# A change to a kernel

A Trainium2 kernel in Tile. Each change is traced through the code before it is run; then its result is given, and at the end why.

## The inputs

From the reference program:

~~~python
D_MODEL = 1024
BATCH = 1
SEQ = 1024
DEPTH = 2
DEC_BATCH = 1
DEC_SEQ = 1024
PAST_LEN = 128
N_EVEN = (DEPTH + 1) // 2
N_ODD = DEPTH // 2
EPS = 1e-5
D_SSD = D_MODEL
SSD_HEAD_DIM = 64
SSD_HEADS = D_SSD // SSD_HEAD_DIM
SSD_GROUPS = 2
SSD_STATE = 64
SSD_CHUNK = 128
D_CONV = 5
CONV_CH = D_SSD + 2 * SSD_GROUPS * SSD_STATE
D_ATT = D_MODEL
DA_HEAD_DIM = 64
DA_HEADS = D_ATT // (2 * DA_HEAD_DIM)
Q_BLOCK = 128
N_BUCKETS = 32
MAX_DISTANCE = 128
IN_AB = D_SSD + CONV_CH + 2 * SSD_HEADS + 4 * D_ATT
D_AB = D_SSD + D_ATT
D_S5 = D_MODEL
S5_GROUP = 16
S5_GROUPS = D_S5 // S5_GROUP
S5_STATE = 64
IN_C = 2 * D_S5
kernel_name = 'hybrid_ssd_diffattn_s5_encoder'
_first_inputs = setup_inputs
_narrow_inputs = setup_inputs
~~~

The reference program's inputs, by name, type and shape:

~~~text
x_prompt: float32 [1, 1024, 1024]
x_sample: float32 [1, 1024, 1024]
norm_w: float32 [2, 1024]
final_norm_w: float32 [1024]
rel_bias: float32 [32, 8]
w_in_ab: float32 [1, 1024, 6432]
conv_w: float32 [1, 5, 1280]
conv_b: float32 [1, 1280]
ssd_dt_bias: float32 [1, 2, 16]
ssd_A_log: float32 [1, 2, 16]
ssd_D: float32 [1, 16]
ssd_norm_w: float32 [1, 1024]
diff_lambda: float32 [1, 4, 64]
diff_subln_w: float32 [1, 128]
w_out_ab: float32 [1, 2048, 1024]
w_in_c: float32 [1, 1024, 2048]
s5_lambda_re: float32 [1, 2, 64, 64]
s5_lambda_im: float32 [1, 2, 64, 64]
s5_log_dt: float32 [1, 2, 64]
s5_B_re: float32 [1, 64, 64, 16]
s5_B_im: float32 [1, 64, 64, 16]
s5_C_re: float32 [1, 2, 64, 16, 64]
s5_C_im: float32 [1, 2, 64, 16, 64]
s5_D: float32 [1, 1024]
w_glu: float32 [1, 1024, 1024]
b_glu: float32 [1, 1024]
w_out_c: float32 [1, 1024, 1024]
~~~

## The kernel

This version passes the check below. Parts that the changes do not touch are left out, as marked.

~~~python
import math
from contextlib import ExitStack, contextmanager
import numpy as np
import concourse.bass as bass
import concourse.bacc as bacc
import concourse.tile as tile
from concourse import mybir
from concourse.bass_utils import run_bass_kernel_spmd
from concourse.masks import make_identity
F32 = mybir.dt.float32
F32R = mybir.dt.float32r
BF16 = mybir.dt.bfloat16
I32 = mybir.dt.int32
AF = mybir.ActivationFunctionType
AL = mybir.AluOpType
# ... lines 16 to 18 left out
S = 1024
D = 1024
NT = 8
H_SSD = 16
# ... lines 23 to 32 stand in the diff
BUCKET_EDGES = (8, 12, 16, 23, 32, 46, 64, 91)
def bucket_onehot():
    rel = np.arange(-1023, 1024)
    n = np.abs(rel)
# ... lines 37 to 40 left out
    return oh
class Kern:
    def __init__(self, ctx, tc, ins, outs):
        self.ctx, self.tc, self.nc = ctx, tc, tc.nc
# ... lines 45 to 50 stand in the diff
        self.ap_ = ctx.enter_context(tc.tile_pool(name="actp", bufs=1))
        self.io = ctx.enter_context(tc.tile_pool(name="io", bufs=1))
        self.ps = ctx.enter_context(tc.tile_pool(name="ps", bufs=1, space=PSUM))
    def nm(self, p):
        self.n += 1
        return f"{p}_{self.n}"
# ... lines 57 to 60 left out
    def psq(self):
        return self.ps.tile([128, 512], F32, tag="q", name=self.nm("q"), bufs=3)
# ... lines 63 to 66 left out
    def psd(self):
        t = self.cur["ps"]
        return self.ps.tile([128, 512], F32, tag=t, name=self.nm(t), bufs=2)
    @contextmanager
    def stream(self, vec, pool=None, bufs=0):
        old = getattr(self, "cur", None)
        self.cur = dict(ps="tr" if vec else "dn", px="v" if vec else "p", ev=(pool, bufs))
        if vec:
            with self.tc.high_priority(offset=VPRIO):
                yield
        else:
            yield
        self.cur = old
    def dma(self, out, in_):
        self.nc.sync.dma_start(out=out, in_=in_)
    def mm(self, out, l, r, start, stop):
        self.nc.tensor.matmul(out, lhsT=l, rhs=r, start=start, stop=stop)
    def tt(self, out, a, b, op, eng=None):
        (eng or self.nc.vector).tensor_tensor(out=out, in0=a, in1=b, op=op)
    def stt(self, out, a, sc, b, op0, op1):
        self.nc.vector.scalar_tensor_tensor(out=out, in0=a, scalar=sc, in1=b, op0=op0, op1=op1)
    def ts(self, out, a, s1, op0, s2=None, op1=None):
        if op1 is None:
            self.nc.vector.tensor_scalar(out=out, in0=a, scalar1=s1, scalar2=None, op0=op0)
        else:
            self.nc.vector.tensor_scalar(out=out, in0=a, scalar1=s1, scalar2=s2, op0=op0, op1=op1)
    def act(self, out, in_, func=AF.Copy, **kw):
        self.nc.scalar.activation(out=out, in_=in_, func=func, **kw)
    def tp(self, out, in_, n=128):
        self.nc.tensor.transpose(out, in_, self.ident[:n, :n])
    C4 = dict(ab=2, E=3, G=2, x=2, y=4)
    def c4(self, sp, tag, shape=(128, 1024)):
# ... lines 99 to 104 left out
    def rsqrt(self, pool, src, n, mul, add, extra=None, tag="rs", fast=False):
        nc = self.nc
        tag = self.cur["px"] + tag
        x = pool.tile([128, n], F32, tag=tag + "x", name=self.nm("rsx"), bufs=2)
        i_ = pool.tile([128, n], I32, tag=tag + "i", name=self.nm("rsi"), bufs=2)
        y = pool.tile([128, n], F32, tag=tag + "y", name=self.nm("rsy"), bufs=2)
        u = pool.tile([128, n], F32, tag=tag + "u", name=self.nm("rsu"), bufs=2)
        if extra is None:
            self.ts(x, src, mul, AL.mult, add, AL.add)
        else:
            self.stt(x, src, mul, extra, AL.mult, AL.add)
        self.ts(i_, x.bitcast(I32), 1, AL.logical_shift_right)
        self.ts(y.bitcast(I32), i_, -1, AL.mult, 0x5F3759DF, AL.add)
        if not fast:
            g = nc.gpsimd
            for _ in range(3):
                self.tt(u, y, y, AL.mult, g)
                self.tt(u, u, x, AL.mult, g)
                g.tensor_scalar(out=u, in0=u, scalar1=-0.5, scalar2=1.5, op0=AL.mult, op1=AL.add)
                self.tt(y, y, u, AL.mult, g)
            return y
        self.ts(x, x, -0.5, AL.mult)
        for _ in range(3):
            if n == 1:
                self.stt(u, y, x, y, AL.mult, AL.mult)
            else:
                self.tt(u, y, y, AL.mult)
                self.tt(u, u, x, AL.mult)
            self.stt(y, u, 1.5, y, AL.add, AL.mult)
        return y
    def setup(self):
# ... lines 136 to 150 left out
        with nc.allow_non_contiguous_dma(reason="small"):
            for t in range(5):
                self.dma(self.cw[:, :, t], i["conv_w"][0, t].rearrange("(b p) -> p b", p=128))
            self.nw = self.ct([128, 2, 8], "nw")
            for l in range(2):
                self.dma(self.nw[:, l, :], i["norm_w"][l].rearrange("(b p) -> p b", p=128))
# ... lines 157 to 160 left out
        self.ts(self.cw, self.cw, 0.5, AL.mult)
        self.ts(self.cb, self.cb, 0.5, AL.mult)
        self.subw = self.ct([128, 128], "subw")
        self.dma(self.subw, i["diff_subln_w"][0:1, :].to_broadcast([128, 128]))
        self.ts(self.subw, self.subw, 0.5 * (1.0 - (0.8 - 0.6 * math.exp(0.0))), AL.mult)
        self.dtb = self.ct([128, 32], "dtb")
        self.dma(self.dtb, i["ssd_dt_bias"].rearrange("o d h -> o (d h)").to_broadcast([128, 32]))
        self.An = self.ct([128, 32], "An")
        self.dma(self.An, i["ssd_A_log"].rearrange("o d h -> o (d h)").to_broadcast([128, 32]))
        self.act(self.An, self.An, AF.Exp)
        self.ts(self.An, self.An, -1.0, AL.mult)
        self.Dk = self.ct([128, 16], "Dk")
        self.dma(self.Dk, i["ssd_D"].to_broadcast([128, 16]))
        with self.tc.tile_pool(name="lam", bufs=1) as p:
            lq = p.tile([128, 4, 64], F32, tag="lq", name="lq")
            self.dma(lq, i["diff_lambda"].rearrange("o a b -> o (a b)").to_broadcast([128, 256]))
# ... lines 177 to 183 left out
            self.stt(self.nlam, sm[:, 1:2], -li, sm[:, 0:1], AL.add, AL.subtract)
    def setup_bias(self, pool):
# ... lines 186 to 196 left out
        self.dma(bd, bh)
        self.tsk = []
        for h in range(8):
# ... lines 200 to 205 stand in the diff
            raw = self.wp.tile([128, 512], F32, tag="raw", name=self.nm("raw"), bufs=WR)
            self.dma(raw, w[k0 + k * 128:k0 + k * 128 + 128, c0:c0 + 512])
            h = self.wp.tile([128, 512], F32R, tag="whl", name=self.nm("wh"), bufs=WB)
# ... lines 209 to 211 left out
            hi.append(h)
            lo.append(l)
        return hi, lo
    def slots(self):
        return [[None, None], [None, None]]
    def slot(self):
        return tuple(self.ap_.tile([128, 4, 512], F32R, tag="act", name=self.nm("ac"), bufs=8)
                     for _ in range(2))
    def load_half(self, sl, th, hf):
        for kq in range(2):
            a = self.slot()
            for n, part in enumerate(a):
                self.dma(part.bitcast(F32), th[n, hf][4 * kq:4 * kq + 4].rearrange("k p t -> p k t"))
            sl[kq][hf] = a
    def load_slots(self, th):
        sl = self.slots()
        for hf in range(2):
            self.load_half(sl, th, hf)
        return sl
    def store_T(self, th, t, kq, hl):
        c = slice((t % 4) * 128, (t % 4) * 128 + 128)
        for n in range(2):
            self.dma(th[n, t // 4][4 * kq:4 * kq + 4, :, c].rearrange("k p t -> p k t"), hl[n].bitcast(F32))
    def store_split(self, src, th, t, kq, scale=1.0, wcol=None):
        hl = [self.ev(F32R).rearrange("p (k t) -> p k t", t=128) for _ in range(2)]
        self.tr_split2(src, hl[0], hl[1], slice(0, 128), scale, wcol)
        self.store_T(th, t, kq, hl)
    def mm_fm(self, out, sl, w, cb, hf):
        hi, lo = w
        c = slice(cb * 128, cb * 128 + 128)
        for k in range(8):
            ah, al = sl[k // 4][hf]
# ... lines 244 to 247 left out
    def mm_tm(self, out, sl, w, t):
        hi, lo = w
        c = slice((t % 4) * 128, (t % 4) * 128 + 128)
        for k in range(8):
            ah, al = sl[k // 4][t // 4]
# ... lines 253 to 256 left out
    def tr_split(self, src, kq, hi, lo, cols):
        p = self.pst().rearrange("p (k t) -> p k t", t=128)
        for k in range(4):
            self.tp(p[:, k, :], src[:, (kq * 4 + k) * 128:(kq * 4 + k) * 128 + 128])
        self.split(p, hi[:, :, cols], lo[:, :, cols])
    def split(self, p, hi, lo, scale=1.0):
        self.act(hi, p, AF.Copy, scale=scale)
        if scale == 1.0:
# ... lines 265 to 272 stand in the diff
    def tr_split2(self, src, hi, lo, cols, scale=1.0, wcol=None):
        p = self.psd().rearrange("p (k t) -> p k t", t=128)
        for k in range(4):
            self.tp(p[:, k, :], src[:, k * 128:k * 128 + 128])
        if wcol is None:
            self.split(p, hi[:, :, cols], lo[:, :, cols], scale)
        else:
            for k in range(4):
# ... lines 281 to 320 stand in the diff
    def silu2(self, p, out):
        th = self.ev()
        self.act(th, p, AF.Tanh, scale=0.5)
        self.stt(out, th, 1.0, p, AL.add, AL.mult)
    def scratch(self, s):
        d = {}
        for h in range(8):
            d["qq", h] = self.dt_([2, 128, 1024], f"qq{s}_{h}")
            d["ql", h] = self.dt_([128, 1024], f"ql{s}_{h}")
            d["kk", h] = self.dt_([2, 128, 1024], f"kk{s}_{h}")
        for nb in range(2):
            for n in ("vh", "vl", "g", "z"):
                d[n, nb] = self.dt_([8, 128, 512], f"{n}{s}_{nb}")
        for b in range(11):
            d["xr", b] = self.dt_([128, 1024], f"xr{s}_{b}")
        for a in range(2):
            d["u", a] = self.dt_([1024, 512], f"u{s}_{a}")
            d["zc", a] = self.dt_([1024, 512], f"zc{s}_{a}")
        for nb in range(2):
# ... lines 340 to 346 stand in the diff
            d["hb", c] = self.dt_([128, 512], f"hb{s}_{c}")
        for t in range(8):
            d["x1a", t] = self.dt_([128, 1024], f"x1a{s}_{t}")
        x1 = self.dt_([1024, 1024], f"x1{s}")
        d["x1"] = x1
        for t in range(8):
            d["x1", t] = x1[t * 128:t * 128 + 128, :]
        d["h"] = [self.dt_([1024, 512], f"h{s}_{q}") for q in range(2)]
        return d
    def proj_fm(self, s, sl, d):
        w = self.i["w_in_ab"][0]
        for blk in (2, 0, 1):
            ww = self.load_w(w, X0 + blk * 512)
            for hf in range(2):
                for cb in range(4 if blk < 2 else 3):
                    b = blk * 4 + cb
                    p = self.psd()
                    self.mm_fm(p, sl, ww, cb, hf)
                    n = 128 if b < 10 else 32
# ... lines 366 to 372 stand in the diff
        for b in (8, 9, 0, 1, 2, 3, 4, 5, 6, 7):
            xr = self.c4(sp, "ab", (128, 1028))
            self.nc.gpsimd.memset(xr[:, 0:2], 0.0)
# ... lines 376 to 378 left out
            self.ts(a, xr[:, 0:1024], self.cw[:, b, 0:1], AL.mult, self.cb[:, b:b + 1], AL.add)
            for t in range(1, 5):
                self.stt(a, xr[:, t:t + 1024], self.cw[:, b, t:t + 1], a, AL.mult, AL.add)
            th = xr[:, 0:1024]
            self.act(th, a, AF.Tanh)
# ... lines 384 to 389 left out
            self.stt(o, th, 1.0, a, AL.add, AL.mult)
            if b != 9:
                for q in range(2):
                    p = self.pst().rearrange("p (k t) -> p k t", t=128)
                    for k in range(4):
                        c = (q * 4 + k) * 128
                        self.tp(p[:, k, :], o[:, c:c + 128])
                    self.act(oT[:, q * 4:q * 4 + 4, :], p)
                if b < 8:
                    self.dma(d["xs", b].rearrange("c p e -> p c e"), oT)
            yield 7.0
    def proj_qk(self, s, sl, d):
        w = self.i["w_in_ab"][0]
        for which, c0 in (("q", Q0), ("k", K0)):
            for blk in range(2):
                ww = self.load_w(w, c0 + blk * 512)
                for cb in range(4):
                    h = blk * 4 + cb
                    for hf in range(2):
                        p = self.psd()
                        self.mm_fm(p, sl, ww, cb, hf)
                        hi, lo = self.ev(F32R), self.ev(F32R)
                        self.split(p, hi, lo, -0.125 if which == "q" else 1.0)
                        c = slice(hf * 512, hf * 512 + 512)
                        hb, lb = hi.bitcast(F32), lo.bitcast(F32)
                        if which == "q":
                            for m in range(2):
                                for r in range(2):
                                    self.dma(d["qq", h][m, r * 64:r * 64 + 64, c], hb[m * 64:m * 64 + 64])
                            self.dma(d["ql", h][:, c], lb)
                        else:
                            self.dma(d["kk", h][0, 0:64, c], hb[0:64])
                            self.dma(d["kk", h][1, 64:128, c], hb[64:128])
# ... lines 423 to 429 stand in the diff
            for t in range(8):
                p = self.psd()
                self.mm_tm(p, sl, ww, t)
                if which == "v":
                    hi, lo = self.ev(F32R), self.ev(F32R)
                    self.split(p, hi, lo)
                    self.dma(d["vh", nb][t], hi.bitcast(F32))
                    self.dma(d["vl", nb][t], lo.bitcast(F32))
                else:
                    o = self.ev()
                    self.silu2(p, o)
                    if which == "g":
                        o4 = o.rearrange("p (h e) -> p h e", e=128)
# ... lines 443 to 449 stand in the diff
        def t(n, shape=SH):
            return sp.tile(list(shape), F32, tag="dt_" + n, name=self.nm(n), bufs=1)
        p = self.pst()
        for c in range(8):
            self.tp(p[:, c * 32:c * 32 + 32], x["dtT"][:, c * 128:c * 128 + 128], 32)
# ... lines 455 to 458 left out
        for dr in range(2):
            self.tt(xb[:, dr], p[:, 0:256].rearrange("p (c d h) -> p d c h", d=2, h=16)[:, dr],
                    self.dtb[:, dr * 16:dr * 16 + 16].unsqueeze(1).to_broadcast([128, 8, 16]), AL.add)
# ... lines 462 to 464 left out
        self.stt(ef, xf, -1.0, xf, AL.mult, AL.max)
        self.act(ef, ef, AF.Exp, scale=-1.0)
        self.ts(uf, ef, 2.0, AL.add)
# ... lines 468 to 470 left out
        self.ts(vf, uf, 1.0 / 17.0, AL.mult)
        for k in (15, 13, 11, 9, 7, 5, 3):
            self.stt(vf, vf, 1.0 / k, uf, AL.add, AL.mult)
        self.stt(vf, vf, 1.0, ef, AL.add, AL.mult)
        self.ts(vf, vf, 2.0, AL.mult)
        dt, a = t("dt"), t("a")
        self.stt(fl(dt), xf, 0.0, vf, AL.max, AL.add)
        for dr in range(2):
            self.tt(a[:, dr], dt[:, dr],
                    self.An[:, dr * 16:dr * 16 + 16].unsqueeze(1).to_broadcast([128, 8, 16]), AL.mult)
# ... lines 481 to 491 left out
        for dr in range(2):
            self.tp(p[:, dr * 128:dr * 128 + 128], acs[:, dr].rearrange("p c h -> p (c h)"))
# ... lines 494 to 519 left out
    def ssd(self, s, x, d, sp):
# ... lines 521 to 537 left out
        self.pending = None
        for c in range(8):
# ... lines 540 to 542 left out
            for g in range(2):
# ... lines 544 to 559 left out
                P = sp.tile([128, 2, 128], F32, tag="P", name=self.nm("P"), bufs=1)
# ... lines 561 to 563 left out
                for dr in range(2):
                    gt = self.c4(sp, "G", (128, 8, 128))
                    self.tt(gt, P[:, dr, :].unsqueeze(1).to_broadcast([128, 8, 128]),
                            B4(x["dt"][:, dr, c, hs], 128), AL.mult, nc.gpsimd)
                    G.append(gt)
                self.tt(G[0], G[0], G[1], AL.add, nc.gpsimd)
                self.tt(E, E, G[0], AL.mult)
                M.append(E)
                yield 7.0
# ... lines 573 to 579 left out
            for dr, Hs in ((0, Hf), (1, Hbc)):
                if Hs is None:
                    continue
                t = y if first else self.c4(sp, "y", (128, 16, 64))
                for g in range(2):
                    gr = slice(64 * g, 64 * g + 64)
                    hs = slice(8 * g, 8 * g + 8)
                    yo = self.psq()
# ... lines 588 to 595 left out
            for g in range(2):
                yd = self.psq()
                for h in range(8):
                    self.mm(yd[:, h * 64:h * 64 + 64], M[g][:, h, :], xc[:, 8 * g + h, :], True, True)
                hs = slice(8 * g, 8 * g + 8)
# ... lines 601 to 609 left out
                    self.tt(Hn, Hn, pv, AL.add)
                Hf = Hn
            zt = self.c4(sp, "y", (128, 2, 512))
            for nb in range(2):
# ... lines 614 to 625 stand in the diff
            hl = [sp.tile([128, 4, 128], F32R, tag="yhl", name=self.nm("yhl"), bufs=2) for _ in range(2)]
            pt = self.pst().rearrange("p (k t) -> p k t", t=128)
            for k in range(4):
                self.tp(pt[:, k, :], yf[:, (kq * 4 + k) * 128:(kq * 4 + k) * 128 + 128])
            for k in range(4):
                wc = self.snw[:, kq * 4 + k:kq * 4 + k + 1]
                self.act(hl[0][:, k, :], pt[:, k, :], AF.Copy, scale=wc)
                self.stt(hl[1][:, k, :], pt[:, k, :], wc, hl[0][:, k, :].bitcast(F32), AL.mult, AL.subtract)
            self.store_T(ys, c, kq, hl)
        yield
    def head(self, s, h, d, hp):
        nc = self.nc
        nb, hc = h // 4, slice((h % 4) * 128, (h % 4) * 128 + 128)
# ... lines 639 to 643 left out
        V = {}
        for n in ("vh", "vl"):
            for q in range(2):
                v = hp.tile([128, 4, 128], F32R, tag="V", name=self.nm("V"), bufs=4)
                self.dma(v.bitcast(F32), d[n, nb][q * 4:q * 4 + 4, :, hc].rearrange("k p e -> p k e"))
                V[n, q] = v
        s0 = hp.tile([128, 8], F32, tag="s0", name=self.nm("s0"), bufs=2)
        for half in range(2):
# ... lines 652 to 656 left out
            self.dma(Tb, bass.AP(tensor=tk.tensor, offset=tk.offset + 127 + w0, ap=[[TOPL - 1, 128], [1, 1408]]))
            self.dma(gt, d["g", nb][half * 4:half * 4 + 4, :, hc].rearrange("k p e -> p k e"))
            for blk in range(2):
                b = half * 2 + blk
                qc = slice(b * 256, b * 256 + 256)
                Q = []
                for m in range(2):
                    q = hp.tile([128, 256], F32R, tag=f"Q{m}", name=self.nm("Q"), bufs=2)
                    self.dma(q.bitcast(F32), d["qq", h][m, :, qc])
                    Q.append(q)
# ... lines 667 to 672 left out
                for t2 in range(2):
                    t = b * 2 + t2
                    cq = slice(t2 * 128, t2 * 128 + 128)
                    E = []
                    st = hp.tile([128, 8], F32, tag="st", name=self.nm("st"), bufs=4)
                    for m in (1, 0):
# ... lines 679 to 692 left out
                        E.append(e)
                    e1, e0 = E
                    nc.vector.reciprocal(out=st[:, 5:6], in_=st[:, 4:5])
                    self.stt(st[:, 4:5], s0[:, t:t + 1], self.nlam, st[:, 5:6], AL.mult, AL.mult)
# ... lines 697 to 699 left out
                    else:
                        self.stt(e0, e1, st[:, 4:5], e0, AL.mult, AL.add)
# ... lines 702 to 705 left out
                    yield 5.0
                pv = self.psv()
                for kt in range(8):
                    q, k4 = kt // 4, kt % 4
                    vh, vl = V["vh", q][:, k4, :], V["vl", q][:, k4, :]
# ... lines 711 to 717 left out
                for t2 in range(2):
                    self.tp(po[:, t2 * 128:t2 * 128 + 128], oT[:, t2 * 128:t2 * 128 + 128])
                for t2 in range(2):
                    self.sumsq(po[:, t2 * 128:t2 * 128 + 128], ssq[:, blk * 2 + t2:blk * 2 + t2 + 1])
# ... lines 722 to 724 left out
                yield 1.0
            self.pending = self.head_out(d["ya"], h, half, oall, ssq, s0, gt, hp)
    def head_out(self, ya, h, half, oall, ssq, s0, gt, hp):
        s2 = hp.tile([128, 4], F32, tag="s2", name=self.nm("s2"), bufs=2)
        sh = s0[:, half * 4:half * 4 + 4]
        self.stt(s2, sh, EPS, sh, AL.mult, AL.mult)
        r = self.rsqrt(hp, ssq, 4, 1.0 / 128.0, None, extra=s2, tag="hr", fast=HFAST)
        self.tt(oall, oall, r.unsqueeze(2).to_broadcast([128, 4, 128]), AL.mult)
        self.tt(oall, oall, gt, AL.mult)
        yield
        py = self.psv()
        for t4 in range(4):
            self.tp(py[:, t4 * 128:t4 * 128 + 128], oall[:, t4, :])
        yh, yl = (o.rearrange("p a b -> p (a b)").bitcast(F32R) for o in (oall, gt))
        self.split(py, yh, yl)
        self.dma(ya[0, half][h], yh.bitcast(F32))
        self.dma(ya[1, half][h], yl.bitcast(F32))
# ... lines 742 to 777 stand in the diff
            return p.tile(list(shape), dt, tag="m_" + n, name=self.nm(n), bufs=bufs)
        def by_pair(src_ps, dst):
            for gp in range(2):
# ... lines 781 to 785 left out
        for n in ("re", "im"):
# ... lines 787 to 789 left out
            self.tp(pp[0:64, 0:128], raw)
# ... lines 791 to 794 left out
        self.dma(ldt, i["s5_log_dt"].rearrange("o d g -> o (d g)").to_broadcast([128, 128]))
        st = t("st", (128, 2, 32))
        for gp in range(2):
            r = slice(64 * gp, 64 * gp + 64)
# ... lines 799 to 804 left out
        mag, th, r, n = v(), v(), v(), v()
        self.tt(mag, lr, st, AL.mult)
        self.act(mag, mag, AF.Exp)
        self.tt(th, li, st, AL.mult)
        MG = 12582912.0
        self.ts(n, th, 1.0 / (2 * math.pi), AL.mult, MG, AL.add)
        self.ts(n, n, -MG, AL.add)
# ... lines 812 to 814 left out
        self.stt(r, n, -c1, th, AL.mult, AL.add)
        self.stt(r, n, -c2, r, AL.mult, AL.add)
        self.stt(r, n, -c3, r, AL.mult, AL.add)
        self.ts(r, r, 0.25, AL.mult)
        q2, sn, cs = v(), v(), v()
        self.tt(q2, r, r, AL.mult)
        def poly(out, co):
            self.ts(out, q2, co[0], AL.mult)
            for c in co[1:]:
                self.stt(out, out, c, q2, AL.add, AL.mult)
        poly(sn, [-1 / 39916800.0, 1 / 362880.0, -1 / 5040.0, 1 / 120.0, -1 / 6.0])
        self.stt(sn, sn, 1.0, r, AL.add, AL.mult)
        poly(cs, [-1 / 3628800.0, 1 / 40320.0, -1 / 720.0, 1 / 24.0, -0.5])
        self.ts(cs, cs, 1.0, AL.add)
        for _ in range(2):
# ... lines 830 to 924 left out
        for q in range(32 // NP):
            pr = slice(q * NP, q * NP + NP)
            G, Hm = {}, {}
            for dr in range(2):
# ... lines 929 to 947 left out
                cv = [Ct[n][:, dr, pr, :].unsqueeze(2).to_broadcast([128, NP, 9, 16]) for n in ("re", "im")]
# ... lines 949 to 956 left out
            for k_ in range(NP):
                pg = q * NP + k_
                pp = self.pst()
                for x in range(4):
                    self.tp(pp[:, x * 128:x * 128 + 128],
# ... lines 962 to 969 left out
            yield 8.0
            for qq in range(NP // 2):
                pk_ = self.pst()
                for j in range(4):
                    k_, gp = 2 * qq + j // 2, j % 2
                    rr = slice(64 * gp, 64 * gp + 64)
# ... lines 976 to 988 left out
                self.stt(m, eye, Dc[:, qi:qi + 1], m, AL.mult, AL.add)
# ... lines 990 to 992 left out
        for a in range(2):
            for gp in range(2):
                for tt in range(8):
# ... lines 996 to 1003 stand in the diff
                p = self.psd()
                self.mm_tm(p, sl, ww, t)
                o = self.ev()
                rows = slice(t * 128, t * 128 + 128)
                if blk < 2:
                    self.act(o, p)
                    self.dma(d["u", blk][rows], o)
# ... lines 1011 to 1017 stand in the diff
            r = self.ev()
            self.dma(r, d["u", a].rearrange("(c t) f -> t c f", t=8)[t])
            self.nc.vector.tensor_copy(out=u[:, :, t, :], in_=r.rearrange("p (g c) -> p g c", c=16))
        U = u.rearrange("p g t c -> p g (t c)")
        for q in range(8):
            p = self.pst()
            for k in range(4):
                self.tp(p[:, k * 128:k * 128 + 128], U[:, 4 * q + k, :])
            self.act(U[:, 4 * q:4 * q + 4, :].rearrange("p g x -> p (g x)"), p)
            yield 0.5
        return U
    def s5_state(self, s, a, U, sp):
# ... lines 1030 to 1033 left out
        for gi in range(16):
# ... lines 1035 to 1038 left out
            p = self.psq().rearrange("p (x c) -> p x c", c=128)
# ... lines 1040 to 1045 left out
            yield 1.0
        ta = [sp.tile([128, 2, 2, 16], F32, tag=f"ta{dr}", name=self.nm("ta"), bufs=1) for dr in range(2)]
        for c in range(1, 128):
            for dr in range(2):
# ... lines 1050 to 1052 left out
                self.tt(tb, old.unsqueeze(1).to_broadcast([128, 2, 2, 16]), self.a8[:, a, dr], AL.mult)
                self.tt(new, new, tb[:, 0], AL.add)
                self.tt(new, new, tb[:, 1, ::-1, :], AL.add)
            if c % 4 == 3:
                yield 3.0
        return X
    def s5_out(self, s, a, U, X, d, sp):
        hrow = d["h"][a].rearrange("(c t) f -> c t f", t=8)
        for q in range(2):
            hb = {}
            for q4 in range(2):
                ps = [self.psq(), self.psq()]
                for k in range(4):
# ... lines 1066 to 1071 left out
                    for gp in range(2):
                        rr = slice(64 * gp, 64 * gp + 64)
# ... lines 1074 to 1079 left out
                for gp in range(2):
                    p = ps[gp]
                    w, h = self.ev(), self.ev()
                    self.act(w, p, AF.Square)
                    self.ts(w, w, 0.044715, AL.mult, 1.0, AL.add)
                    self.tt(w, w, p, AL.mult)
                    self.act(w, w, AF.Tanh, scale=math.sqrt(2.0 / math.pi))
                    self.stt(h, w, 1.0, p, AL.add, AL.mult)
# ... lines 1088 to 1090 left out
                yield 4.3
            for gp in range(2):
                kf = a * 4 + gp * 2 + q
                for hf in range(2):
                    p = self.pst()
                    for t4 in range(4):
                        for q4 in range(2):
                            self.mm(p[64 * q4:64 * q4 + 64, t4 * 128:t4 * 128 + 128], hb[gp, q4][:, hf * 4 + t4, :],
                                    self.ident, True, True)
                    hl = [self.ev(F32R), self.ev(F32R)]
                    self.split(p, hl[0], hl[1], 0.5)
# ... lines 1102 to 1134 stand in the diff
        fw = []
        for nb in range(2):
            c = slice(nb * 512, nb * 512 + 512)
            ww = self.load_w(self.i["w_out_c"][0], nb * 512)
            if nb == 1:
                for x in range(2):
                    fw.append(self.ev())
                    self.dma(fw[x], self.i["final_norm_w"][x * 512:x * 512 + 512].unsqueeze(0)
                             .to_broadcast([128, 512]))
            for t in range(8):
                p = self.psd()
                self.mm_tm(p, sl, ww, t)
                x2 = self.ev()
                self.dma(x2, rows[t][:, c])
                self.tt(x2, p, x2, AL.add)
                self.sumsq(x2, ss[:, t, nb:nb + 1])
                if nb == 0:
                    self.dma(d["x2", 0][t], x2)
                else:
                    sm = self.small(1)
                    self.tt(sm, ss[:, t, 0:1], ss[:, t, 1:2], AL.add, self.nc.gpsimd)
                    r = self.rsqrt(self.io, sm, 1, 1.0 / D, EPS, fast=s == 1)
                    x0 = self.ev()
                    self.dma(x0, d["x2", 0][t])
# ... lines 1159 to 1165 stand in the diff
            try:
                next(g)
            except StopIteration as e:
                return e.value
    @staticmethod
    def drain(g):
        for _ in g:
            pass
    def run(self):
        tc = self.tc
        self.setup()
        xs = [self.i["x_prompt"][0], self.i["x_sample"][0]]
# ... lines 1178 to 1201 stand in the diff
                f(sp)
        def ST(sp):
# ... lines 1204 to 1211 stand in the diff
                self.drain(self.conv(s, d[s], sp, x))
                self.ssd_dt(x, d[s], sp)
                self.drain(self.ssd(s, x, d[s], sp))
            return f
        def HH(s):
            def f(sp):
                self.pending = None
                for h in range(8):
                    self.drain(self.head(s, h, d[s], sp))
# ... lines 1221 to 1223 left out
        def S5(s):
            def f(sp):
                for a in range(2):
                    g = self.s5_in(s, a, d[s], sp)
                    U = self.result(g)
# ... lines 1229 to 1253 stand in the diff
            for i, sh in enumerate(out_shapes)]
    with tile.TileContext(nc, schedule_with_timeline_sim=True) as tc:
        with ExitStack() as ctx:
            k = Kern(ctx, tc, ins, [o[0] for o in outs])
            k.run()
    return k
def kernel(**inputs):
# ... lines 1261 to 1263 left out
    build(nc, [(n, a.shape) for n, a in arrays.items()], [(1, S, D), (1, S, D)])
# ... lines 1265 to 1267 left out
~~~

## The check

Each version is built for the chip and then run in the instruction-level simulator with its race detector on. The run must end, and the outputs must be finite and agree with the reference within bounds. A version can fail by a data race, a semaphore race, a deadlock, NaN or inf, wrong values, a read of memory that it has not written, or a refusal by the build. The simulator fills memory that was never written with NaN and refuses most reads of bytes that still belong to an earlier tile. Tile gives a tile its slot at its first write; tiles of one tag take their slots in the order in which the code first writes them, while other ready work may be reordered; a deadlock over slots is found when the kernel is built. The race detector takes semaphore waits and drains, with what follows from them, as order. Queue order serves between TensorE's matmuls and transposes, except in the row-tile case below; on another engine it does not order a compute instruction's write after an earlier compute instruction's read, whatever the distance. It also counts as data races, when nothing orders them, two engines on one PSUM bank and 32-partition quadrant, reads included; two matmuls from different row tiles of one tiling mode into one bank and quadrant; and two Pool instructions in which different Q7 cores both read or both write the same 16 partitions, the cores being counted from each operand's start partition. A wait on an engine's compute instruction covers its earlier compute instructions. Most reads of SBUF or PSUM bytes last written under another tensor's name are refused, padding included.

## Change 1, to the kernel above

~~~diff
--- before.py
+++ after.py
@@ -23,10 +23,9 @@
 H_ATT = 8
 EPS = 1e-5
 VPRIO = 1000000
-EVD, EVG, EVS = 5, 14, 7
+EVD, EVS = 5, 7
 EB, ACOMB = 4, 2
 HFAST = True
-NDEL = 2
 WB, WR = 18, 4
 TOPL = 2048
 Z0, X0, DT0, Q0, K0, V0, G0 = 0, 1024, 2304, 2336, 3360, 4384, 5408
@@ -45,6 +44,7 @@
         self.i = ins
         self.outs = outs
         self.n = 0
+        self.queue = []
         self.dram = ctx.enter_context(tc.tile_pool(name="dram", bufs=1, space=DRAM))
         self.const = ctx.enter_context(tc.tile_pool(name="const", bufs=1))
         self.wp = ctx.enter_context(tc.tile_pool(name="wp", bufs=1))
@@ -200,6 +200,9 @@
             t = self.dt_([128, TOPL], f"tsk{h}")
             self.dma(t, bd[h:h + 1, :].to_broadcast([128, TOPL]))
             self.tsk.append(t)
+    def tick(self):
+        if self.queue:
+            self.queue.pop(0)()
     def load_w(self, w, c0, k0=0):
         hi, lo = [], []
         for k in range(8):
@@ -265,8 +268,9 @@
             self.tt(lo, p, hi.bitcast(F32), AL.subtract)
         else:
             self.stt(lo, p, scale, hi.bitcast(F32), AL.mult, AL.subtract)
-    def sumsq(self, x, acc):
-        j = self.io.tile([128, x.free_size()], BF16, tag=self.cur["px"] + "junk", name=self.nm("junk"), bufs=1)
+    def sumsq(self, x, acc, j=None):
+        if j is None:
+            j = self.io.tile([128, x.free_size()], BF16, tag=self.cur["px"] + "junk", name=self.nm("junk"), bufs=1)
         self.act(j, x, AF.Square, accum_out=acc)
     def small(self, n, tag="sm"):
         return self.io.tile([128, n], F32, tag=self.cur["px"] + tag, name=self.nm(tag), bufs=4)
@@ -281,40 +285,48 @@
                 w = wcol[:, k:k + 1]
                 self.act(hi[:, k, cols], p[:, k, :], AF.Copy, scale=w)
                 self.stt(lo[:, k, cols], p[:, k, :], w, hi[:, k, cols].bitcast(F32), AL.mult, AL.subtract)
-    def norm_T(self, sl, rows, nw):
+    def norm_first(self, sl, x, nw, p):
+        wb = p.tile([128, 1024], F32, tag="wb", name="wb", bufs=1)
+        self.dma(wb, nw.unsqueeze(0).to_broadcast([128, 1024]))
+        jk = p.tile([128, 1024], BF16, tag="jk", name="jk", bufs=1)
         for hf in range(2):
             a = [self.slot(), self.slot()]
             sl[0][hf], sl[1][hf] = a
-            for t4 in range(4):
-                ss = self.small(2)
-                x = []
+            xt = p.tile([128, 4, 1024], F32, tag="xt", name=self.nm("xt"), bufs=2)
+            ss = p.tile([128, 4], F32, tag="ss", name=self.nm("ss"), bufs=2)
+            for t in range(4):
+                r0 = (hf * 4 + t) * 128
+                self.dma(xt[:, t, :], x[r0:r0 + 128, :])
+                self.sumsq(xt[:, t, :], ss[:, t:t + 1], jk)
+            r = self.rsqrt(p, ss, 4, 1.0 / D, EPS, fast=True)
+            for t in range(4):
                 for kq in range(2):
-                    x.append(self.ev())
-                    self.dma(x[kq], rows(hf * 4 + t4)[:, kq * 512:kq * 512 + 512])
-                    self.sumsq(x[kq], ss[:, kq:kq + 1])
-                self.tt(ss[:, 0:1], ss[:, 0:1], ss[:, 1:2], AL.add)
-                r = self.rsqrt(self.io, ss[:, 0:1], 1, 1.0 / D, EPS, fast=True)
-                for kq in range(2):
-                    self.ts(x[kq], x[kq], r, AL.mult)
-                    self.tr_split2(x[kq], a[kq][0], a[kq][1], slice(t4 * 128, t4 * 128 + 128),
-                                   wcol=nw[:, 4 * kq:4 * kq + 4])
-                yield 1.0
-    def norm_out(self, x, ss, th, t, nw):
-        self.tt(ss[:, 0:1], ss[:, 0:1], ss[:, 1:2], AL.add)
-        r = self.rsqrt(self.io, ss[:, 0:1], 1, 1.0 / D, EPS)
-        for kq in range(2):
-            self.ts(x[kq], x[kq], r, AL.mult)
-            self.store_split(x[kq], th, t, kq, wcol=nw[:, 4 * kq:4 * kq + 4])
-    def norm_D(self, rows, th, nw):
-        for t in range(8):
+                    c = slice(kq * 512, kq * 512 + 512)
+                    self.stt(xt[:, t, c], xt[:, t, c], r[:, t:t + 1], wb[:, c], AL.mult, AL.mult)
+                    q = self.psq().rearrange("p (k t) -> p k t", t=128)
+                    for k in range(4):
+                        self.tp(q[:, k, :], xt[:, t, kq * 512 + k * 128:kq * 512 + k * 128 + 128])
+                    o = slice(t * 128, t * 128 + 128)
+                    self.split(q, a[kq][0][:, :, o], a[kq][1][:, :, o])
+    def norm_rows(self, sl, rows, nw, r):
+        def one(t):
+            hf, c = t // 4, slice((t % 4) * 128, (t % 4) * 128 + 128)
+            if t % 4 == 0:
+                sl[0][hf], sl[1][hf] = self.slot(), self.slot()
             x = [self.ev(), self.ev()]
             for kq in range(2):
                 self.dma(x[kq], rows(t)[:, kq * 512:kq * 512 + 512])
-            ss = self.small(2)
+            rt = r and r(t)
+            if rt is None:
+                ss = self.small(2)
+                for kq in range(2):
+                    self.sumsq(x[kq], ss[:, kq:kq + 1])
+                self.tt(ss[:, 0:1], ss[:, 0:1], ss[:, 1:2], AL.add)
+                rt = self.rsqrt(self.io, ss[:, 0:1], 1, 1.0 / D, EPS, fast=True)
             for kq in range(2):
-                self.sumsq(x[kq], ss[:, kq:kq + 1])
-            self.norm_out(x, ss, th, t, nw)
-            yield 1.0
+                self.ts(x[kq], x[kq], rt, AL.mult)
+                self.tr_split2(x[kq], sl[kq][hf][0], sl[kq][hf][1], c, wcol=nw[:, 4 * kq:4 * kq + 4])
+        return [lambda t=t: one(t) for t in range(8)]
     def ev(self, dt=F32):
         pool, bufs = self.cur["ev"]
         return pool.tile([128, 512], dt, tag="ev", name=self.nm("ev"), bufs=bufs)
@@ -340,7 +352,7 @@
             d["x2", nb] = self.dt_([8, 128, 512], f"x2{s}_{nb}")
         for b in range(8):
             d["xs", b] = self.dt_([8, 128, 128], f"xs{s}_{b}")
-        for n in ("h0", "ys", "ya", "h1", "hg", "yc"):
+        for n in ("ys", "ya", "hg", "yc"):
             d[n] = {(p, hf): self.dt_([8, 128, 512], f"{n}{s}_{p}{hf}") for p in range(2) for hf in range(2)}
         d["acs"] = self.dt_([2, 8, 16, 128], f"acs{s}")
         for c in range(7):
@@ -366,7 +378,7 @@
                     o = self.ev()
                     self.act(o[0:n], p[0:n, :])
                     self.dma(d["xr", b][0:n, hf * 512:hf * 512 + 512], o[0:n])
-                    yield 5.2
+                    self.tick()
     def conv(self, s, d, sp, x):
         dtT = x["dtT"] = self.c4(sp, "y", (32, 1024))
         self.dma(dtT, d["xr", 10][0:32])
@@ -423,7 +435,7 @@
                             self.dma(d["kk", h][0, 64:128, c], lb[0:64])
                             self.dma(d["kk", h][1, 0:64, c], lb[64:128])
                         yield 5.2
-    def proj_tm(self, s, sl, d, which, c0):
+    def proj_tm(self, s, sl, d, which, c0, nxt=None):
         w = self.i["w_in_ab"][0]
         for nb in range(2):
             ww = self.load_w(w, c0 + nb * 512)
@@ -443,7 +455,8 @@
                         self.tt(o4, o4, self.subw.unsqueeze(1).to_broadcast([128, 4, 128]), AL.mult,
                                 self.nc.gpsimd)
                     self.dma(d[which, nb][t], o)
-                yield 5.2
+                if nxt and nb == 1 and t >= 4:
+                    nxt.pop(0)()
     def ssd_dt(self, x, d, sp):
         nc = self.nc
         SH = (128, 2, 8, 16)
@@ -614,12 +627,12 @@
                 self.dma(zt[:, nb, :], d["z", nb][c])
             yf = y.rearrange("p h e -> p (h e)")
             self.stt(yf, yf, 0.5, zt.rearrange("p a b -> p (a b)"), AL.mult, AL.mult)
-            self.pending = self.ssd_out(d["ys"], c, yf, sp)
+            self.pending = self.ssd_out(d["ys"], c, yf, zt, sp)
             yield 6.0
         self.flush()
-    def ssd_out(self, ys, c, yf, sp):
+    def ssd_out(self, ys, c, yf, zt, sp):
         ss = self.small(1)
-        self.sumsq(yf, ss)
+        self.sumsq(yf, ss, zt.rearrange("p a b -> p (a b)"))
         r = self.rsqrt(self.io, ss, 1, 1.0 / D, EPS, fast=True)
         self.ts(yf, yf, r, AL.mult)
         for kq in range(2):
@@ -742,36 +755,36 @@
     def flush(self):
         if self.pending is not None:
             next(self.pending, None)
-    def out0(self, s, d, part, x):
+    def out0(self, s, d, part, x, sl1=None):
         sl = self.load_slots(d[("ys", "ya")[part]])
-        ss = None
         if part == 1:
-            ss = self.io.tile([128, 8, 2], F32, tag="oss", name=self.nm("oss"), bufs=2)
-        def norm(t):
-            xx = [self.ev(), self.ev()]
-            for kq in range(2):
-                self.dma(xx[kq], d["x1", t][:, kq * 512:kq * 512 + 512])
-            self.norm_out(xx, ss[:, t], d["h1"], t, self.nw[:, 1, :])
+            ss = self.io.tile([128, 2, 8], F32, tag="oss", name=self.nm("oss"), bufs=2)
+            r = [None, None]
+            nxt = self.norm_rows(sl1, lambda t: d["x1", t], self.nw[:, 1, :],
+                                 lambda t: r[t // 4][:, t % 4:t % 4 + 1])
         for nb in range(2):
             c = slice(nb * 512, nb * 512 + 512)
             ww = self.load_w(self.i["w_out_ab"][0], nb * 512, part * 1024)
             for t in range(8):
                 p = self.psd()
                 self.mm_tm(p, sl, ww, t)
-                r = self.ev()
-                self.dma(r, x[t * 128:t * 128 + 128, c] if part == 0 else d["x1a", t][:, c])
-                self.tt(r, p, r, AL.add)
+                o = self.ev()
+                self.dma(o, x[t * 128:t * 128 + 128, c] if part == 0 else d["x1a", t][:, c])
+                self.tt(o, p, o, AL.add)
                 if part == 0:
-                    self.dma(d["x1a", t][:, c], r)
-                else:
-                    self.dma(d["x1", t][:, c], r)
-                    self.sumsq(r, ss[:, t, nb:nb + 1])
-                    if nb == 1 and t >= NDEL:
-                        norm(t - NDEL)
-                yield 5.2
+                    self.dma(d["x1a", t][:, c], o)
+                    continue
+                self.dma(d["x1", t][:, c], o)
+                self.sumsq(o, ss[:, nb, t:t + 1])
+                if nb == 1:
+                    if t % 4 == 3:
+                        h = slice(t - 3, t + 1)
+                        self.tt(ss[:, 0, h], ss[:, 0, h], ss[:, 1, h], AL.add)
+                        r[t // 4] = self.rsqrt(self.io, ss[:, 0, h], 4, 1.0 / D, EPS, tag="or", fast=True)
+                    if t >= 4:
+                        nxt.pop(0)()
         if part == 1:
-            for t in range(8 - NDEL, 8):
-                norm(t)
+            self.queue += nxt
     def s5_setup(self, p):
         nc, i = self.nc, self.i
         def t(n, shape, dt=F32, bufs=1):
@@ -996,8 +1009,7 @@
                     g0 = 32 * a + 16 * gp
                     self.dma(self.T[a][:, tt * 16:tt * 16 + 16, gp, :],
                              Kd[g0:g0 + 16, :, (7 - tt) * 16:(7 - tt) * 16 + 128])
-    def proj_1(self, s, d):
-        sl = self.load_slots(d["h1"])
+    def proj_1(self, s, d, sl):
         for blk in range(4):
             ww = self.load_w(self.i["w_in_c"][0], blk * 512)
             for t in range(8):
@@ -1011,7 +1023,7 @@
                 else:
                     self.silu2(p, o)
                     self.dma(d["zc", blk - 2][rows], o)
-                yield 5.2
+                self.tick()
     def s5_in(self, s, a, d, sp):
         u = sp.tile([128, 32, 8, 16], F32, tag="u", name=self.nm("u"), bufs=1)
         for t in range(8):
@@ -1102,33 +1114,45 @@
                     for n in range(2):
                         self.dma(d["hg"][n, hf][kf], hl[n].bitcast(F32))
             yield 1.0
-    def glu(self, s, d):
+    def glu(self, s, d, big=None):
         sl = self.load_slots(d["hg"])
+        ex = big or self.cur["ev"][0]
+        ld = lambda: (ex.tile([128, 512], F32, tag="ld", name=self.nm("ld"), bufs=6) if big else self.ev())
+        sy = None
+        if big:
+            sy = [[tuple(big.tile([128, 4, 512], F32R, tag="yc", name=self.nm("yc"), bufs=8) for _ in range(2))
+                   for _ in range(2)] for _ in range(2)]
         late = []
+        def store(y, t, nb):
+            if big:
+                c = slice((t % 4) * 128, (t % 4) * 128 + 128)
+                self.tr_split2(y, sy[nb][t // 4][0], sy[nb][t // 4][1], c, 0.125)
+            else:
+                self.store_split(y, d["yc"], t, nb, 0.125)
         for nb in range(2):
-            bg = self.ev()
+            bg = ld()
             self.dma(bg, self.i["b_glu"][0:1, nb * 512:nb * 512 + 512].to_broadcast([128, 512]))
             ww = self.load_w(self.i["w_glu"][0], nb * 512)
             hrow = d["h"][nb].rearrange("(c t) f -> t c f", t=8)
             zrow = d["zc", nb].rearrange("(c t) f -> t c f", t=8)
             for t in range(8):
-                h2, zc = self.ev(), self.ev()
+                h2, zc = ld(), ld()
                 self.dma(h2, hrow[t])
                 self.dma(zc, zrow[t])
                 self.tt(h2, h2, zc, AL.mult, self.nc.gpsimd)
                 p = self.psd()
                 self.mm_tm(p, sl, ww, t)
                 if late:
-                    self.store_split(*late.pop())
+                    store(*late.pop())
                 y = zc
                 self.tt(y, p, bg, AL.add)
                 self.act(y, y, AF.Tanh, scale=0.5)
                 self.stt(y, y, 1.0, h2, AL.add, AL.mult)
-                late.append((y, d["yc"], t, nb, 0.125))
-                yield 5.7
-        self.store_split(*late.pop())
-    def out1(self, s, d, out):
-        sl = self.load_slots(d["yc"])
+                late.append((y, t, nb))
+        store(*late.pop())
+        return sy
+    def out1(self, s, d, out, sl=None):
+        sl = sl or self.load_slots(d["yc"])
         rows = d["x1"].rearrange("(c t) f -> t c f", t=8)
         orow = out.rearrange("(c t) f -> t c f", t=8)
         ss = self.io.tile([128, 8, 2], F32, tag="fss", name=self.nm("fss"), bufs=2)
@@ -1159,7 +1183,6 @@
                     for x, xx in ((0, x0), (1, x2)):
                         self.stt(xx, xx, r, fw[x], AL.mult, AL.mult)
                         self.dma(orow[t][:, x * 512:x * 512 + 512], xx)
-                yield 5.2
     @staticmethod
     def result(g):
         while True:
@@ -1178,24 +1201,18 @@
         d = [self.scratch(0), self.scratch(1)]
         def work(name, side="left"):
             return tc.tile_pool(name=name, bufs=1, side=side, reuse_waits="tile")
-        def rows0(s):
-            return lambda t: xs[s][t * 128:t * 128 + 128, :]
-        def D0(s):
-            if s == 0:
-                sl = self.slots()
-                with self.tc.high_priority(offset=VPRIO):
-                    self.drain(self.norm_T(sl, rows0(s), self.nw[:, 0, :]))
-            else:
-                sl = self.load_slots(d[s]["h0"])
-            yield from self.proj_fm(s, sl, d[s])
-            yield from self.proj_tm(s, sl, d[s], "z", Z0)
-            yield from self.proj_qk(s, sl, d[s])
-            yield from self.proj_tm(s, sl, d[s], "v", V0)
-            yield from self.proj_tm(s, sl, d[s], "g", G0)
-        def P(bufs, pool, *gs):
+        def D0(s, sl, nxt=None):
+            self.proj_fm(s, sl, d[s])
+            for which, c0 in (("z", Z0), ("qk", 0), ("v", V0), ("g", G0)):
+                if which == "qk":
+                    self.drain(self.proj_qk(s, sl, d[s]))
+                else:
+                    self.proj_tm(s, sl, d[s], which, c0, nxt if which == "g" else None)
+            self.queue += nxt or []
+        @contextmanager
+        def P(bufs, pool):
             with self.stream(False, pool, bufs):
-                for g in gs:
-                    self.drain(g)
+                yield
         def V(name, f, bufs=0):
             with self.stream(True), work(name) as sp:
                 self.cur["ev"] = (sp, bufs)
@@ -1204,8 +1221,6 @@
             self.setup_bias(sp)
         def MS(sp):
             self.drain(self.s5_setup(sp))
-        def N0(sp):
-            self.drain(self.norm_D(rows0(1), d[1]["h0"], self.nw[:, 0, :]))
         def SS(s):
             def f(sp):
                 x = {}
@@ -1229,25 +1244,37 @@
                     X = self.result(self.s5_state(s, a, U, sp))
                     self.drain(self.s5_out(s, a, U, X, d[s], sp))
             return f
-        def O0(s, part):
-            return self.out0(s, d[s], part, xs[s])
+        def NF(sp):
+            self.norm_first(sl0, xs[0], self.i["norm_w"][0], sp)
+        sl0, sl1, h0, h1 = (self.slots() for _ in range(4))
+        V("nf", NF)
         with work("evd", "right") as ep:
-            P(EVD, ep, D0(0))
+            with P(EVD, ep):
+                D0(0, sl0, self.norm_rows(sl1, lambda t: xs[1][t * 128:t * 128 + 128, :], self.nw[:, 0, :], None))
             V("bias", ST)
             V("msetup", MS)
-            V("n0", N0, 8)
             V("ssd0", SS(0))
             V("head0", HH(0))
-            P(EVD, ep, D0(1), O0(0, 0))
+            with P(EVD, ep):
+                D0(1, sl1)
+                self.out0(0, d[0], 0, xs[0])
             V("ssd1", SS(1))
-            P(EVD, ep, O0(0, 1), self.proj_1(0, d[0]))
+            with P(EVD, ep):
+                self.out0(0, d[0], 1, xs[0], h0)
+                self.proj_1(0, d[0], h0)
             V("head1", HH(1))
-            P(EVD, ep, O0(1, 0), O0(1, 1), self.proj_1(1, d[1]))
+            with P(EVD, ep):
+                self.out0(1, d[1], 0, xs[1])
+                self.out0(1, d[1], 1, xs[1], h1)
+                self.proj_1(1, d[1], h1)
             V("s50", S5(0), EVS)
             V("s51", S5(1), EVS)
-            P(EVD, ep, self.glu(0, d[0]), self.out1(0, d[0], self.outs[0]))
-        with work("evg", "right") as ep:
-            P(EVG, ep, self.glu(1, d[1]), self.out1(1, d[1], self.outs[1]))
+            with P(EVD, ep):
+                self.glu(0, d[0])
+                self.out1(0, d[0], self.outs[0])
+            with work("big") as big, P(EVD, ep):
+                sy = self.glu(1, d[1], big)
+                self.out1(1, d[1], self.outs[1], sy)
 def build(nc, names_shapes, out_shapes):
     ins = {n: nc.dram_tensor(f"in_{n}_dram", sh, F32, kind="ExternalInput").ap() for n, sh in names_shapes}
     outs = [nc.dram_tensor(f"out_{i}_dram", sh, F32, kind="ExternalOutput").ap()
~~~

### Trace

1. Hunks in order.
- Constants: `EVG` and `NDEL` go; `EVD=5`, `EVS=7` stay.
- `self.queue = []` and `tick()` are added: each call pops one closure and runs it.
- `sumsq` takes an optional junk target `j`.
- `norm_T`, `norm_out` and `norm_D` go. `norm_first` (tags `wb`, `jk`, `xt`, `ss`, `q`, `act`) and `norm_rows` (eight closures, tags `act`, `ev`, `sm`) come.
- `scratch` drops DRAM `h0`, `h1`.
- `proj_fm` calls `self.tick()` in place of its yield.
- `proj_tm` takes `nxt` and pops at `nb == 1 and t >= 4`.
- `ssd_out` uses `zt` as the junk target.
- `out0` batches statistics in `ss` of [128, 2, 8], pops `nxt` and puts the rest on the queue.
- `proj_1` takes `sl` and ticks.
- `glu`/`out1` may keep `yc` in SBUF: tags `ld` (6) and `yc` (8).
- `run` is rewired around `sl0, sl1, h0, h1`.

2. `sumsq` and `ssd_out`. The target is `zt.rearrange("p a b -> p (a b)")`, 1024 F32 columns, and `yf` is [128, 1024], so the shapes match. `zt` is last read by `self.stt(yf, yf, 0.5, zt..., ...)`, and the ACT write follows that in the same tile's dependency history. `zt` has tag `y` with 4 slots; its life now reaches into the pending generator, which `self.pending` already held for `yf`. When that pending generator is advanced is in left-out lines, so slot pressure on `y` cannot be counted exactly here.

3. `norm_first`. For hf=0, `a = [self.slot(), self.slot()]` makes four `act` tiles, and hf=1 four more: 8 of `bufs=8`. `xt` is filled 128 rows at a time, and `ss[:, t:t+1]` gets one column per t, so all 4 are written before `rsqrt(p, ss, 4, ...)`. With `fast=True` and n=4 the printed `tt`/`stt` branch serves. `r[:, t:t+1]` is a [128,1] scalar. The `stt` writes `xt` in place at identical addresses, with `wb` loaded by DMA under its own name. `self.split(q, ...)` runs with scale 1.0, the norm weight being already applied. Columns `t*128` for t=0..3 cover all 512 of each half, so `sl0` is complete. Pool bytes per partition: `wb` 4096, `jk` 2048, `xt` 2×16384, plus small ones, about 38 KiB; this work pool opens before `evd`. The resident total cannot be formed from the printed lines.

4. Which half of `act` does `sl1` take? `norm_rows.one(t)` makes new tiles at `t % 4 == 0`: at t=0 for hf=0, at t=4 for hf=1. In `D0(0, sl0, ...)`, `proj_tm(..., "g", ..., nxt)` pops at nb=1: t=4 runs one(0), t=5 one(1), t=6 one(2), t=7 one(3). The first four `act` slots held `sl0` hf=0, whose last reader is `mm_tm` with nb=1, t=3 (`sl[k // 4][t // 4]`). That matmul is written before the pop at t=4, so the slots can free and no cycle arises. Afterwards `nxt` holds one(4)..one(7), and `self.queue += nxt or []` puts four closures on the queue.

5. Who drains these four, and when? `tick` is called in `proj_fm` and `proj_1` only. `V("bias")`, `msetup`, `ssd0` and `head0` have no tick in the printed code, and left-out lines are untouched, so none can name this new method. The queue therefore still holds four closures when `D0(1, sl1)` enters `proj_fm`.

6. `proj_fm` by hand with `sl1`. The loops are `for blk in (2, 0, 1)`, `for hf in range(2)`, `for cb in range(4 if blk < 2 else 3)`. Blk 2 comes first and has 3 cb values:
- hf=0, cb=0 (b=8): `mm_fm` reads `sl1[.][0]`, complete from one(0..3); then tick runs one(4), which makes the four hf=1 tiles and writes columns 0:128.
- hf=0, cb=1 (b=9): tick runs one(5), columns 128:256.
- hf=0, cb=2 (b=10): tick runs one(6), columns 256:384.
- hf=1, cb=0 (b=8): `self.mm_fm(p, sl, ww, cb, hf)` runs before this trip's tick. It takes `ah, al = sl[k // 4][hf]` with hf=1. one(7), which writes columns 384:512, has not been issued.
Only after that matmul group does tick run one(7).

7. Does that matmul need columns 384:512? The matmul lines of `mm_fm` are left out, but `p` is [128, 512] and the caller copies `self.act(o[0:n], p[0:n, :])` and stores it to `hf * 512:hf * 512 + 512` of `d["xr", b]`. All 512 time steps of the half are needed, and tokens 896..1023 come from the columns that one(7) writes. Could one(7) be moved ahead by the scheduler? The read is written first in program order, so the later write is a write-after-read and stays behind the matmul. Tile keeps that order; it does not supply a missing producer.

8. What do those bytes hold? The new hf=1 tiles take slots last used by `sl0` hf=1. Columns 384:512 of each 512-column row in them were written under the earlier tile's name and not since. The matmul's moving operand thus reads bytes that still belong to an earlier tile, for all 8 values of k and for both hi and lo parts. The simulator refuses such a read. Even were it let through, block b=8 would be computed from the other input's last 128 tokens.

9. Does the same slip occur in `proj_1`? There each blk has 8 values of t. Blk 0: `mm_tm` with t=0..3 reads hf=0, and ticks after t=0..3 run one(4)..one(7). `mm_tm` at t=4 is the first reader of hf=1, after one(7). Four ticks precede it, so this place closes. In `out0` part 1, `r[0]` is set at t=3 and one(0) pops at t=4; `r[1]` is set at t=7, before the queued one(4). Both are in time. `ss[:, 0, h]` and `ss[:, 1, h]` are written by the `sumsq` of nb=0 and nb=1 first.

10. `glu(1, d[1], big)`. Live `ld` tiles at most: `bg`, the previous `y`, `h2`, `zc`, and a second `bg` at the change of nb, within 6. `yc` makes 8 tiles, and `store` covers every t in 0..7 for each nb; the last is flushed by `store(*late.pop())`, so `sy` is full before `out1`. `big` needs 6×2048 + 8×8192 = 77824 bytes, 76 KiB, beside `evd` at 10 KiB; the resident pools are partly in left-out lines, so this sum cannot be completed.

11. Weighing. The fault of steps 6 to 8 is fixed by the loop counts: three ticks stand before a reader that needs four. It holds on every schedule. The unsummed space of `big` and `nf` is only a possibility of an earlier build refusal. The forecast is that the simulator stops at the hf=1, b=8 matmul of the second `proj_fm`, on a read of bytes that still hold another tile's data.

Verdict before the run: it reads memory that it has not written, or goes out of bounds (chance of passing: 4 in 100).

### Result

The version read memory that it had not written, or went out of bounds.

~~~text
RuntimeError: Attempt to read data for sbuf tensor ac_2546_12571 (id: 1785) accessed memory that's potentially conflicting with
  - ac_19_411 (line 221, 
~~~

## Trying a fix

Steps 6 to 8 found this. The cut message's reader `ac_2546_12571` fits the `sl1` hf=1 tile that one(4) makes, and `ac_19_411` likely its `sl0` predecessor. `proj_fm` must run its fourth closure before that matmul; step 9 clears `proj_1`.

~~~diff
--- before.py
+++ after.py
@@ -372,4 +372,5 @@
             for hf in range(2):
                 for cb in range(4 if blk < 2 else 3):
+                    self.tick()
                     b = blk * 4 + cb
                     p = self.psd()
@@ -379,5 +380,4 @@
                     self.act(o[0:n], p[0:n, :])
                     self.dma(d["xr", b][0:n, hf * 512:hf * 512 + 512], o[0:n])
-                    self.tick()
     def conv(self, s, d, sp, x):
         dtT = x["dtT"] = self.c4(sp, "y", (32, 1024))
~~~

With the tick first, one(4) to one(6) precede the three hf=0 groups and one(7) precedes the first hf=1 group, so all 512 columns are written. The old hf=1 readers are already behind in `proj_tm`. No tile is added, and neither `p` nor `o` is open during a tick. The build had already passed its space and slot checks. What remains is a later fault, in `out0`, `ssd_out` or the `big` path, which the first one hid. Chance of passing: 86 in 100.

The patched version passed the check.

The pass confirms that moving the tick ahead of each matmul group supplies the missing producer; the two edits were run together, and the patched version was not run on a chip. The patch cures the fault and keeps the queue and the deferral. It gives up the place of each closure behind its group in program order. Running the remaining closures in `D0`, right after the `g` projection, should by the printed code also serve (not run), but would give up their deferral into `proj_fm`.

## Why change 1 failed

The rule is the check's own: most reads of bytes that still belong to an earlier tile are refused, this matmul's among them. Before the change, `load_slots(d[s]["h0"])` filled both halves before `proj_fm`, so every read had a producer earlier in program order.

A chip would be harmed by the code's order: the last 128 tokens of block b=8 would be computed from stale first-input data (not run); the hf=1 groups of b=9 and b=10 stand after `one(7)`.

The trace in hindsight. Steps 4 to 8 decided it, and they hold. The results bear out step 8's refusal and, through the patched version's pass, the order that step 6 found missing. The counts in steps 9 and 10 hold: four ticks precede t=4 in `proj_1`, and 6×2048 + 8×8192 = 77824.

Step 7 rested partly on the left-out `mm_fm` lines, and inferred the full width from the caller's 512-column copy; the pass, with `one(7)` moved ahead of that read, agrees with it. The space doubts of steps 3 and 10 are settled for the build, since the failing version reached the simulator. Step 2's doubt about the `y` slots is settled as far as a deadlock found at build goes.

To carry over. When producers are deferred to a queue drained one per consumer trip, count the pops before the first read of what each closure writes, with the trip count of the block that runs first.
